# A change to a kernel

A Trainium2 kernel in raw Bass for eight cores. Each change is traced through the code before it is run; then its result is given, and at the end why.

## The inputs

From the reference program:

~~~python
D_MODEL = 1024
BATCH = 8
SEQ = 2048
DEPTH = 2
DEC_BATCH = 1
DEC_SEQ = 16384
CHUNK = 128
D_A = D_MODEL // 2
A_HEAD_DIM = 128
A_HEADS = D_A // A_HEAD_DIM
D_B = D_MODEL // 2
B_GROUP_DIM = 128
B_GROUPS = D_B // B_GROUP_DIM
D_PROJ_AB = 2 * D_A + D_B
D_MIX_AB = D_A + D_B
D_C = D_MODEL
CONV_W = 3
D_FF = ((8 * D_MODEL // 3 + 127) // 128) * 128
N_EVEN = (DEPTH + 1) // 2
N_ODD = DEPTH // 2
EPS = 1e-6
def setup_inputs(seed: int = 0) -> dict:
    key = jax.random.key(seed)
    ks = jax.random.split(key, 20)
    f32 = jnp.float32
    nrm = lambda k, shape, scale: jax.random.normal(k, shape, f32) * scale
    return {
        "x_prompt": jax.random.normal(ks[0], (BATCH, SEQ, D_MODEL), f32),
        "x_sample": jax.random.normal(ks[1], (DEC_BATCH, DEC_SEQ, D_MODEL), f32),
        "norm_mix": 1.0 + nrm(ks[2], (DEPTH, D_MODEL), 0.02),
        "w_in_ab": nrm(ks[3], (N_EVEN, D_MODEL, D_PROJ_AB), D_MODEL ** -0.5),
        "sgu_gain": 1.0 + nrm(ks[4], (N_EVEN, A_HEADS, A_HEAD_DIM), 0.02),
        "w_s": nrm(ks[5], (N_EVEN, A_HEADS, CHUNK, CHUNK), CHUNK ** -0.5),
        "b_s": 1.0 + nrm(ks[6], (N_EVEN, A_HEADS, CHUNK), 0.02),
        "w_out_ab": nrm(ks[7], (N_EVEN, D_MIX_AB, D_MODEL), D_MIX_AB ** -0.5),
        "w_in_c": nrm(ks[8], (N_ODD, D_MODEL, 3 * D_C), D_MODEL ** -0.5),
        "conv_w_c": nrm(ks[9], (N_ODD, CONV_W, D_C), CONV_W ** -0.5),
        "conv_b_c": nrm(ks[10], (N_ODD, D_C), 0.02),
        "w_out_c": nrm(ks[11], (N_ODD, D_C, D_MODEL), D_C ** -0.5),
        "norm_ffn": 1.0 + nrm(ks[12], (DEPTH, D_MODEL), 0.02),
        "w_up": nrm(ks[13], (DEPTH, D_MODEL, 2 * D_FF), D_MODEL ** -0.5),
        "ffn_conv_w": nrm(ks[14], (DEPTH, CONV_W, 2 * D_FF), CONV_W ** -0.5),
        "ffn_conv_b": nrm(ks[15], (DEPTH, 2 * D_FF), 0.02),
        "w_down": nrm(ks[16], (DEPTH, D_FF, D_MODEL), D_FF ** -0.5),
        "final_norm": 1.0 + nrm(ks[17], (D_MODEL,), 0.02),
    }
~~~

## The kernel

This version passes the check below. Parts that the changes do not touch are left out, as marked.

~~~python
import numpy as np
import ml_dtypes
import concourse.bass as bass
import concourse.mybir as mybir
from concourse.bass_utils import run_bass_kernel_spmd
F32 = mybir.dt.float32
BF16 = mybir.dt.bfloat16
AF = mybir.ActivationFunctionType
ALU = mybir.AluOpType
AX = mybir.AxisListType
NPBF = ml_dtypes.bfloat16
D = 1024
# ... lines 13 to 18 left out
TW = 412
# ... lines 20 to 25 left out
HC = 6
EPS = 1e-6
SLABS = ("p", "s")
NST = 3
NBF = 6
# ... lines 31 to 34 left out
for _k in ([("wf", j) for j in range(4)] + [("wv", j) for j in range(4)] + [("wu", j) for j in range(4)]
           + [("wfT", g) for g in range(4)] + [("oab", o) for o in range(8)]
           + [("oc", o) for o in range(8)] + [("cin", j, x) for j in range(8) for x in range(3)]
           + [("up", l, i, x) for l in range(2) for i in range(NFC) for x in range(2)]
           + [("dn", l, g, o) for l in range(2) for g in range(3) for o in range(8)]
           + [("dl", l, h) for l in range(2) for h in range(4)] + [("edg", x) for x in range(2)]):
# ... lines 41 to 51 left out
def build_program():
# ... lines 53 to 76 left out
    WST = [nc.alloc_sbuf_tensor("WST%d" % i, [128, 1024], F32) for i in range(NST)]
    WBF = [nc.alloc_sbuf_tensor("WBF%d" % i, [128, 1024], BF16) for i in range(NBF)]
    SCR = nc.alloc_sbuf_tensor("SCR", [128, 17408 + 12 * TW], BF16)
# ... lines 80 to 99 left out
    BIG = BR[:, :].rearrange("p (c n) -> p c n", c=8)
# ... lines 101 to 105 left out
    SQ = SCR[:, 17408:17408 + 8 * TW].rearrange("p (c n) -> p c n", c=8)
    RS2 = [f32_of(SCR, 17408 + (8 + 2 * i) * TW, TW) for i in range(2)]
    CG, CV, SG = [[f32_of(SCR, 2 * CW * (3 * x + i), CW) for i in range(3)] for x in range(3)]
    HT = [f32_of(SCR, 18 * CW + 2 * TW * i, TW) for i in range(8 - HC)]
    XA = [f32_of(SCR, 9216 + 2048 * i, 1024) for i in range(2)]
    XH = [SCR[:, 13312 + 1024 * i:14336 + 1024 * i] for i in range(2)]
    ZB = [SCR[:, 15360 + 1024 * i:16384 + 1024 * i] for i in range(2)]
    WVU = SCR[:, 0:8192].rearrange("p (w c n) -> p w c n", w=2, c=8)
    TAB = SCR[:, 8192:16384].rearrange("p (t b k) -> p t b k", t=4, b=4)
    PB = [SCR[:, 8192 + 4096 * i:12288 + 4096 * i].rearrange("p (c r k) -> p c r k", c=8, r=2) for i in range(2)]
    T1 = f32_of(SCR, 16384, 512)
    PP = [SCR[:, 17408 + 2048 * i:19456 + 2048 * i] for i in range(2)]
    LOOP = {"p": (BR, 4 * W), "s": (SCR, 8192)}
# ... lines 119 to 121 left out
    YR = [SCR[:, 2048 * i:2048 * i + 2048].rearrange("p (b k) -> p b k", b=4) for i in range(4)]
# ... lines 123 to 131 left out
    wplan, wat = [], {}
    def plan(key, unit, ncols):
        n = sum(1 for w in wplan if w[3] is not None)
        wat[key] = len(wplan)
        wplan.append((key, UNITS[unit], ncols, None if key[0] in ("wv", "wu", "edg") else n))
# ... lines 137 to 140 left out
    def plan_ffn(s, l):
        for g in range(4):
            for n, i in enumerate(GROUPS[g]):
                for x in range(2):
                    plan(("up", s, l, i, x), ("up", l, i, x), 1024)
                if g and n == 1:
                    for o in range(8):
                        plan(("dn", s, l, g - 1, o), ("dn", l, g - 1, o), 768)
        for h in range(4):
            plan(("dl", s, l, h), ("dl", l, h), 1024)
    FRONT_UNITS = {"p": ("wv", "wu", "wf"), "s": ("wfT", "wv", "wu")}
    for s in SLABS:
# ... lines 153 to 155 left out
        if s == "s":
            for x in range(2):
                plan(("edg", s, x), ("edg", x), 1024)
        plan_lin("oab", s)
        plan_ffn(s, 0)
        for j in range(8):
            for x in range(3):
                plan(("cin", s, j, x), ("cin", j, x), 1024)
        plan_lin("oc", s)
        plan_ffn(s, 1)
    NW = len(wplan)
    by_slot = {w[3]: w[0] for w in wplan if w[3] is not None}
    def wslot(key):
        return WBF[wplan[wat[key]][3] % NBF]
# ... lines 170 to 174 left out
    def first_ups(l):
        f = [("up", l, 0, t) for t in range(3)]
        more = [("up", l, 1, t) for t in range(3)]
        for t in (3, 4):
            more += [("up", l, 0, t), ("up", l, 1, t)]
        return f, more
    def lin_to_norm(c, n, m):
        out = [("lin", (c, 0), o, t) for o in range(8) for t in range(3)]
        out += [("mask", m, 0), ("sq", n, 0)]
        hq = []
        for o in range(8):
            for t in (3, 4):
                out.append(("lin", (c, 1), o, t))
                out += hq[:2 if o < 7 else 4]
                del hq[:2 if o < 7 else 4]
            if o in (0, 3, 6):
                k = o // 3
                out += [("ns", n, k), ("rs", n, k)]
                if k < 2:
                    out.append(("sq", n, k + 1))
                hq = [("h", n, k, ch) for ch in range(8)]
        return out + hq + [("sq", n, 3), ("mask", m, 1)]
    def down_to_norm(l, n, m):
        out = []
        for t in range(5):
            for o in range(8):
                out.append(("lin", ("dl", l), o, t))
# ... lines 202 to 209 left out
            if t < 4:
                out.append(("sq", n, t))
        return out
    def ffn_steps(l, first_done):
        out = []
        for g in range(4):
            for k, i in enumerate(GROUPS[g]):
                out += [("up", l, i, t) for t in range(5) if not (first_done and i < 2)]
                if g and k == 1:
                    out += [("lin", ("dn", l, g - 1), o, t) for o in range(8) for t in range(5)]
        return out
    def with_sq4(x, n):
        k = x.index(("rs", n, 3))
        return x[:k + 1] + [("sq", n, 4)] + x[k + 1:]
# ... lines 224 to 230 left out
        for n, st in enumerate(base):
# ... lines 232 to 235 left out
    def uv_tile(s, T):
        nq = UVT[s][T][1]
        out = [("vv", T, 0)]
        before = T > 0
# ... lines 240 to 243 left out
        if before:
            out.append(("sp", T - 1, pq - 1))
            out += [("gt", T - 1, o) for o in range(4)]
# ... lines 247 to 257 left out
    def uv_end(s):
        T = len(UVT[s]) - 1
        nq = UVT[s][T][1]
        return [("sp", T, nq - 2), ("sp", T, nq - 1)] + [("gt", T, o) for o in range(4)]
    def front_p():
        out = [("sq", 4, 0)] + root(0) + [("sq", 4, 1)] + hs(0) + root(1) + [("sq", 4, 2)] + hs(1)
        out += root(2) + [("sq", 4, 3)] + spread(uv_tile("p", 0), hs(2))
        out += root(3) + [("sq", 4, 4)] + spread(uv_tile("p", 1), hs(3))
# ... lines 266 to 278 left out
    def front_s():
        out = [("wp", g, k) for g in range(4) for k in range(4)]
        for G in range(8):
            for p in range(8):
                j = 8 * G + p
                out.append(("zb", j))
# ... lines 285 to 290 left out
        out += [("sq", 4, 5), ("zp", 7)] + root(5) + [("sq", 4, 0)] + hs(5) + root(0) + [("sq", 4, 1)] + hs(0)
        out += root(1) + [("sq", 4, 2)] + root(2) + [("sq", 4, 3)] + spread(uv_tile("s", 0), hs(1) + hs(2))
        out += root(3) + [("sq", 4, 4)] + spread(uv_tile("s", 1), hs(3))
        out += root(4) + spread(uv_tile("s", 2), hs(4)) + uv_tile("s", 3) + uv_tile("s", 4) + uv_end("s")
        return out + [("hz",)]
    def after_front():
# ... lines 297 to 300 left out
        out += with_sq4(norm_tail([("mc", 0, t) for t in range(3)], [("mc", 0, 3), ("mc", 0, 4)], 0), 0)
        out += [("mc", j, t) for j in range(1, 8) for t in range(5)]
# ... lines 303 to 306 left out
        for t in (3, 4):
            out += [("ns", 3, t), ("rs", 3, t)]
            if t == 3:
                out.append(("sq", 3, 4))
            out += [("h", 3, t, c) for c in range(8)]
        return out
    A_SHARE = {"up": 0.9, "dn": 0.7, "mc": 2.9}
    def with_first_stage(steps):
        def room(st):
            if st[0] == "up" and st[2] >= 2:
                return A_SHARE["up"]
            if st[0] == "lin" and st[1][0] == "dn":
                return A_SHARE["dn"]
            if st[0] == "mc" and st[1] >= 1:
                return A_SHARE["mc"]
# ... lines 322 to 324 left out
        for st in steps:
            out.append(st)
            have += room(st)
            while u < 128 and have >= (u + 0.5) * per:
# ... lines 329 to 337 left out
    every_lin = every("lin")
    every_up = every("up")
    every_mc = every("mc")
    every_ns = every("ns")
    every_vv = every("vv")
    every_gt = every("gt")
# ... lines 344 to 350 left out
    S_pool0 = Sig(nc, "pool_memsets", range(6))
# ... lines 352 to 355 left out
    S_win = [Sig(nc, "weights_in%d" % m, range(m, NW, NST), 16) for m in range(NST)]
    S_wbf = Sig(nc, "weights_cast", [k for k in range(NW) if wplan[k][0][0] != "edg"])
# ... lines 358 to 367 left out
    S_gb = Sig(nc, "gate_bias", every("gt"))
    S_gt = Sig(nc, "gate_done", every("gt"))
# ... lines 370 to 410 left out
    S_hd = Sig(nc, "h_low_chunks", every_ns)
    S_hp = Sig(nc, "h_high_chunks", [k for k in every_ns if k[2] < 5])
    S_hg = Sig(nc, "h_high_gain", [k for k in every("h") if k[3] >= HC and k[2] < 5])
# ... lines 414 to 439 left out
    def last_user(key):
        if key[0] == "wf":
            return S_fm[3, 3]
        if key[0] == "wfT":
            return S_wpm[key[2], 3]
        if key[0] == "up":
            return (S_ug, S_uv)[key[4]][(*key[1:4], 4)]
        if key[0] == "cin":
            return S_qm[(*key[1:3], 4)]
        if key[0] == "dn":
            return S_lm[key[1], key[0:1] + key[2:4], key[4], 4]
        if key[0] == "dl":
            return S_lm[key[1], ("dl", key[2]), 2 * key[3] + 1, 4]
        return S_lm[key[1], (key[0], key[2]), key[3], 2 if key[2] == 0 else 4]
    def lin_weight(s, c, o):
        if c[0] == "dn":
            g = GROUPS[c[2]]
            return ("dn", s, c[1], c[2], o), [(i % 8, slice(k * 128, (k + 1) * 128)) for k, i in enumerate(g)]
        if c[0] == "dl":
            b = 128 * (o % 2)
            return ("dl", s, c[1], o // 2), [(i % 8, slice(k * 256 + b, k * 256 + b + 128)) for k, i in enumerate(GROUPS[3])]
        return (c[0], s, c[1], o), [(k, slice(k * 128, (k + 1) * 128)) for k in range(8)]
    lin_bank = {k: n % 6 for n, k in enumerate(every_lin)}
    def x_ready(s, n, t):
# ... lines 464 to 470 left out
        c = [("oab", 0 if t < 3 else 1), ("dl", 0), ("oc", 0 if t < 3 else 1), ("dl", 1)][m]
# ... lines 472 to 478 left out
    def sp_program(e):
        nxt = {"k": 0}
        def weights_to(k):
            while nxt["k"] <= min(k, NW - 1):
                kk = nxt["k"]
                m = kk % NST
                if kk >= NST:
                    if wplan[kk - NST][0][0] == "edg":
                        e.wait_ge(*S_hd["s", 4, 5])
                    else:
                        e.wait_ge(*S_wbf[kk - NST])
                n = wplan[kk][2]
                e.dma_start(out=WST[m][:, 0:n], in_=wpack[wplan[kk][1], :, 0:n]).then_inc(S_win[m].s, 16)
                nxt["k"] += 1
        def x_tile(s, t):
            t0, tn = TT[t]
            if s == "p":
                lo, hi = max(t0, HALO), min(t0 + tn, HALO + 2048)
                e.dma_start(out=X[:, :, lo:hi], in_=xt[s][:, :, lo - HALO:hi - HALO]).then_inc(S_xin[t].s, 16)
            else:
                e.wait_ge(*S_yst[t]["p"])
                e.dma_start(out=X[:, :, t0:t0 + tn], in_=xt[s][:, :, t0:t0 + tn]).then_inc(S_xin[t].s, 16)
        x_tile("p", 0)
        consts = [(gvec[:, :], gvec_d.rearrange("p a b -> p (a b)")), (gain[:, :], gain_d[:, :]),
                  (T1, wsT_d.rearrange("q h p -> q (h p)")), (bias[:, :], bias_d.rearrange("p a b -> p (a b)")),
                  (ccw[:, :], ccw_d.rearrange("p a b -> p (a b)")), (ccb[:, :], ccb_d[:, :]),
                  (fcw[:, :], fcw_d.rearrange("p l a b -> p (l a b)")), (fcb[:, :], fcb_d.rearrange("p l b -> p (l b)")),
                  (CDt[:, :], CD_d.rearrange("p a b -> p (a b)")), (WAt[:, :], WA_d[:, :]),
                  (maskt["p"][:, :], maskd["p"].rearrange("p c m -> p (c m)")),
                  (maskt["s"][:, :], maskd["s"].rearrange("p c m -> p (c m)"))]
        for dst, src in consts:
            e.dma_start(out=dst, in_=src).then_inc(S_const.s, 16)
        x_tile("p", 1)
        weights_to(2)
        x_tile("p", 2)
        weights_to(wat["wv", "p", 3] + 1)
        x_tile("p", 3)
        weights_to(wat["wu", "p", 3])
        x_tile("p", 4)
        e.dma_start(out=SCR[:, 8192:16384], in_=TAB_d[:, :]).then_inc(S_tab.s, 16)
        weights_to(wat["dl", "p", 1, 3])
        e.wait_ge(*S_uv["p", 1, NFC - 1, 4])
        e.dma_start(out=MB, in_=MB_d[:, :]).then_inc(S_mb.s, 16)
        weights_to(wat["wfT", "s", 3])
        e.wait_ge(*S_lm["p", ("dl", 1), 7, 4])
        e.wait_ge(S_zst[0].s, S_zst[0].end)
        e.wait_ge(S_zst[1].s, S_zst[1].end)
        for j in range(NPAIR):
            if j >= 8:
                e.wait_ge(*S_zbm[j - 4])
            elif j >= 4:
                e.wait_ge(*S_zhm[j - 4])
            e.dma_start(out=ZR[j % 4], in_=Zd[j:j + 65:64, 0:128, :].rearrange("r s c -> s r c")).then_inc(S_z[j % 4].s, 16)
            if j == 6:
                weights_to(wat["wu", "s", 3])
            if j in (16, 24, 32, 40, 48):
                x_tile("s", (j - 16) // 8)
        weights_to(wat["dl", "s", 1, 3])
# ... lines 537 to 542 stand in the diff
            if key is None:
                return
            m, nout = up_no[key], CT[key[3]][2]
            e.wait_ge(*S_cgc[key])
            e.activation(out=SG[m % 3][:, 0:nout], in_=CG[m % 3][:, 0:nout], func=AF.Silu).then_inc(S_sg.s, 1)
            late["silu"] = None
        def square(s, n, t):
            tn = norm_cols(t)
            i = ns_no[s, n, t]
            if i:
                e.wait_ge(*S_nmm[every_ns[i - 1]])
            if t == 5:
                for x in range(2):
                    kk = wat["edg", s, x]
                    e.wait_ge(*S_win[kk % NST][kk])
                    ins = e.activation(out=SQ[:, :, 125 * x:125 * x + 125], in_=edge(x), func=AF.Square)
                ins.then_inc(S_nsq.s, 1)
                return
            e.wait_ge(*x_ready(s, n, t))
            if (s, n, t) == ("p", 4, 0):
                e.wait_ge(*S_pool0[5])
            t0 = TT[t][0]
            e.activation(out=SQ[:, :, 0:tn], in_=X[:, :, t0:t0 + tn], func=AF.Square).then_inc(S_nsq.s, 1)
        def inverse_root(s, n, t):
            tn = norm_cols(t)
            i = ns_no[s, n, t]
            R = RS2[i % 2][:, 0:tn]
            e.wait_ge(*S_nmm[s, n, t])
            if i >= 2:
                e.wait_ge(*S_hd[every_ns[i - 2]])
                if every_ns[i - 2][2] < 5:
                    e.wait_ge(*S_hp[every_ns[i - 2]])
            e.activation(out=R, in_=bank(6, tn), func=AF.Ln, bias=epsT[:, 0:1], scale=float(1.0 / D)).then_inc(S_nln.s, 1)
            e.wait_ge(*S_nln[s, n, t])
            e.activation(out=R, in_=R, func=AF.Exp, scale=-0.5).then_inc(S_nrs.s, 1)
        def up(s, l, i, t):
            key = (s, l, i, t)
            m = up_no[key]
            b, nout = 2 * (m % 3), CT[t][2]
            fw = fcw[:, l * 132:(l + 1) * 132].rearrange("p (a b) -> p a b", a=3)
            fb = fcb[:, l * 44:(l + 1) * 44]
            e.wait_ge(*S_ug[key])
            if m >= 3:
                e.wait_ge(*S_sg[every_up[m - 3]])
            e.activation(out=CG[m % 3][:, 0:nout], in_=PS[:, b * 512 + 1:b * 512 + 1 + nout], func=AF.Identity,
                         bias=fb[:, i:i + 1], scale=fw[:, 1, i:i + 1]).then_inc(S_cga.s, 1)
            silu()
            j = NFC + i
# ... lines 591 to 595 left out
            late["silu"] = key
        def mixer_c(s, j, t):
# ... lines 598 to 603 left out
            e.copy(out=CV[sl][:, 0:hn], in_=bank(b, hn)).then_inc(S_qt.s, 1)
# ... lines 605 to 612 left out
            if m >= 2:
                e.wait_ge(*S_vn[every_vv[m - 2]])
            e.activation(out=VV[s][m % 2], in_=bank(1 + m % 2), func=AF.Gelu_apprx_tanh).then_inc(S_vg.s, 1)
            e.wait_ge(*S_vg[s, T, i])
            if m >= 3:
                e.wait_ge(*S_sp[every_vv[m - 3]])
            e.activation(out=VN[s][m % 3], in_=VV[s][m % 2], func=AF.Square, scale=float(128 ** -0.5)).then_inc(S_vsq.s, 1)
        def u_chunk(s, T, o):
            n = 128 * UVT[s][T][1]
            e.wait_ge(*S_um[s, T, o])
            if T:
                e.wait_ge(*S_gt[s, T - 1, o])
            e.activation(out=UU[s][o][:, 0:n], in_=bank(0, n), func=AF.Gelu_apprx_tanh).then_inc(S_ug0.s, 1)
        def copy_f(nb, q):
            if q >= 2:
                e.wait_ge(*S_fm[nb, q])
                if nb:
                    e.wait_ge(*S_rx[nb - 1, 2 * q - 3])
                else:
                    e.wait_ge(*S_gt["p", 3, q - 2])
                e.copy(out=FC[q - 2], in_=bank(4 * (nb % 2) + q)).then_inc(S_fc.s, 1)
        def radix(nb):
            e.wait_ge(*S_rx[nb, 3])
            e.activation(out=YN[:, nb, :], in_=YR[3][:, nb, :], func=AF.Copy, scale=-1.0).then_inc(S_yn.s, 1)
        def d4(g, b):
            if b % 2 == 0:
                e.wait_ge(*S_dm[g, b])
                if g >= 2:
                    e.wait_ge(*S_cm[g - 2, 3])
                e.copy(out=PP[g % 2][:, 512 * b:512 * b + 512], in_=bank(b)).then_inc(S_dea.s, 1)
        def c4(g, b):
            if b == 0:
                e.wait_ge(*S_cm[g, b])
                e.copy(out=BIG[:, 4 + g, 3:1024:4], in_=PS[:, 2048:2304])
                e.copy(out=BIG[:, 4 + g, 2047:1026:-4], in_=PS[:, 2304:2560]).then_inc(S_cea.s, 1)
            if b == 2:
                e.wait_ge(*S_cm[g, b])
                e.copy(out=BIG[:, 4 + g, 4:2049:4], in_=bank(6)).then_inc(S_cea.s, 1)
        def fold(g, k):
            if k % 2 == 0:
                e.wait_ge(*S_wpm[g, k])
                for x in range(2):
                    c = 2 * k + x
                    ins = e.activation(out=WP[:, c, :, g * 128:(g + 1) * 128], in_=fold_out(g, k, x), func=AF.Copy,
                                       scale=gvec[:, 32 + c:33 + c])
                ins.then_inc(S_wpa.s, 1)
        def stage_b(j):
            if j % 2 == 0:
                G, p = j // 8, j % 8
                e.wait_ge(*S_zbm[j])
                if G >= 2:
                    e.wait_ge(*S_zpm[G - 2, 1])
                e.copy(out=PB[G % 2][:, :, :, 32 * p:32 * p + 32], in_=stage_b_out(j)).then_inc(S_zba.s, 1)
        def halo_b(j):
            if j == 3:
                e.wait_ge(*S_zhm[3])
                e.copy(out=phb[:, :], in_=bank(3, 128)).then_inc(S_zhe.s, 1)
        def halo_p():
            e.wait_ge(*S_hpm[0])
            v = PS[:, 1792:1824].rearrange("p (g j x) -> p g j x", g=4, j=4)
            e.copy(out=BIG[:, 4:8, 2051:2054], in_=v[:, :, 0:3, 0]).then_inc(S_hpe.s, 1)
            e.copy(out=BIG[:, 4:8, 0:3], in_=v[:, :, 3:0:-1, 1]).then_inc(S_hpe.s, 1)
        def stage_p(G):
            e.wait_ge(*S_zpm[G, 0])
            stage_p_evict(e.copy, G, 0).then_inc(S_zpa.s, 1)
        def a_load(u):
            if u < 2:
                e.wait_ge(*S_dm[3, 3])
            else:
                e.wait_ge(*S_an[u - 2])
            e.dma_start(out=XA[u % 2], in_=xas[u]).then_inc(S_xa[u % 2].s, 16)
        def a_square(u):
            if u == 0:
                a_load(0)
                a_load(1)
            e.wait_ge(*S_xa[u % 2][u])
            if u >= 2:
                e.wait_ge(*S_am[u - 2])
            e.activation(out=XH[u % 2], in_=XA[u % 2], func=AF.Square, scale=float(D ** -0.5),
                         accum_out=stat[:, 16 + u % 4:17 + u % 4]).then_inc(S_as.s, 1)
        def stage_a(u):
            e.wait_ge(*S_am[u])
            if u >= 2:
                e.wait_ge(*S_zst[u % 2][u - 2])
            e.copy(out=ZB[u % 2], in_=PS[:, 3072:4096]).then_inc(S_ae.s, 1)
            if u + 2 < 128:
                a_load(u + 2)
            e.wait_ge(*S_ae[u])
            e.dma_start(out=Zd[:, u, :], in_=ZB[u % 2]).then_inc(S_zst[u % 2].s, 16)
# ... lines 702 to 711 stand in the diff
                    square(s, *st[1:])
                elif st[0] == "rs":
                    inverse_root(s, *st[1:])
                elif st[0] == "vv":
                    v_chunk(s, *st[1:])
                elif st[0] == "uu":
                    u_chunk(s, *st[1:])
                elif st[0] == "ff":
                    copy_f(*st[1:])
                elif st[0] == "rx":
                    radix(*st[1:])
                elif st[0] == "d4":
                    d4(*st[1:])
                elif st[0] == "c4":
                    c4(*st[1:])
                elif st[0] == "wp":
                    fold(*st[1:])
                elif st[0] == "zb":
                    stage_b(*st[1:])
                elif st[0] == "zh":
                    halo_b(*st[1:])
                elif st[0] == "zp":
                    stage_p(*st[1:])
                elif st[0] == "hp":
                    halo_p()
                elif st[0] == "asq":
                    a_square(*st[1:])
                elif st[0] == "sa":
                    stage_a(*st[1:])
    def edge(x):
        kk = wat["edg", "s", x]
        return WST[kk % NST][:, 0:1000].rearrange("p (c n) -> p c n", c=8)
    def fold_out(g, k, x):
        b = (4 * g + k) % 6
        return PS[:, b * 512 + 256 * x:b * 512 + 256 * x + 256].rearrange("p (r k) -> p r k", r=2)
    def stage_b_out(j):
        return bank(j % 3).rearrange("p (c r k) -> p c r k", c=8, r=2)
    def stage_p_evict(copy, G, h):
        b = 4 + 2 * (G % 2) + h
        v = bank(b).rearrange("p (g j x k) -> p g k j x", g=2, j=8, x=2)
        dst = BIG[:, 4 + 2 * h:6 + 2 * h, 3:2051].rearrange("p g (k n) -> p g k n", n=128)
        copy(out=dst[:, :, :, 8 * G:8 * G + 8], in_=v[:, :, :, :, 0])
        if G:
            return copy(out=dst[:, :, :, 128 - 8 * G:120 - 8 * G:-1], in_=v[:, :, :, :, 1])
        copy(out=dst[:, :, :, 127:120:-1], in_=v[:, :, :, 1:8, 1])
        return copy(out=dst[:, :, :, 64], in_=v[:, :, :, 0, 1])
    def dve_program(e):
# ... lines 759 to 764 left out
        def mask(s, m, side):
            lo = 0 if side == 0 else W - 3
            c = [("oab", side), ("dl", 0), ("oc", side), ("dl", 1)][m]
# ... lines 768 to 770 left out
        def normed(s, n, t, c):
# ... lines 772 to 775 left out
            if t == 5:
# ... lines 777 to 780 left out
                if c == 7:
                    ins.then_inc(S_hd.s, 1)
                return
            if c >= HC:
# ... lines 785 to 787 left out
            if c == HC - 1:
                ins.then_inc(S_hd.s, 1)
        def up(s, l, i, t):
# ... lines 791 to 856 left out
            k = gt_no[s, T, o]
            if k:
                e.wait_ge(*S_gt[every_gt[k - 1]])
            e.scalar_tensor_tensor(out=T1[:, 0:n].rearrange("p (q k) -> p q k", q=nq),
                                   in0=bank(GB[o], n).rearrange("p (q k) -> p q k", q=nq), scalar=gain[:, o:o + 1],
                                   in1=bias[:, 128 * o:128 * o + 128].rearrange("p (x k) -> p x k", x=1
                                                                               ).to_broadcast([128, nq, 128]),
                                   op0=ALU.mult, op1=ALU.add).then_inc(S_gb.s, 1)
            e.wait_ge(*S_gb[s, T, o])
            e.tensor_tensor(out=BIG[:, o, lo:hi], in0=T1[:, i0:i0 + hi - lo], in1=UU[s][o][:, i0:i0 + hi - lo],
                            op=ALU.mult).then_inc(S_gt.s, 1)
        def radix(nb):
            b = 4 * (nb % 2)
            y0, y2, yb, yd = [y[:, nb, :] for y in YR]
            e.wait_ge(*S_fc[nb, 2])
            if nb:
                e.wait_ge(*S_rx[nb - 1, 5])
            e.tensor_tensor(out=TA, in0=bank(b), in1=FC[0], op=ALU.add).then_inc(S_rx.s, 1)
            e.tensor_tensor(out=yb, in0=bank(b), in1=FC[0], op=ALU.subtract).then_inc(S_rx.s, 1)
            e.wait_ge(*S_fc[nb, 3])
            e.tensor_tensor(out=TC, in0=bank(b + 1), in1=FC[1], op=ALU.add).then_inc(S_rx.s, 1)
            e.tensor_tensor(out=yd, in0=bank(b + 1), in1=FC[1], op=ALU.subtract).then_inc(S_rx.s, 1)
            e.wait_ge(*S_rx[nb, 2])
            e.tensor_tensor(out=y0, in0=TA, in1=TC, op=ALU.add).then_inc(S_rx.s, 1)
            e.tensor_tensor(out=y2, in0=TA, in1=TC, op=ALU.subtract).then_inc(S_rx.s, 1)
        def d4(g, b):
            if b % 2 == 1:
                e.wait_ge(*S_dm[g, b])
                if g >= 2:
                    e.wait_ge(*S_cm[g - 2, 3])
                e.tensor_copy(out=PP[g % 2][:, 512 * b:512 * b + 512], in_=bank(b)).then_inc(S_ded.s, 1)
        def c4(g, b):
            if b == 1:
                e.wait_ge(*S_cm[g, b])
                e.tensor_copy(out=BIG[:, 4 + g, 5:1026:4], in_=PS[:, 2560:2816])
                e.tensor_copy(out=BIG[:, 4 + g, 2049:1028:-4], in_=PS[:, 2816:3072]).then_inc(S_ced.s, 1)
            if b == 3:
                e.wait_ge(*S_cm[g, b])
                e.tensor_copy(out=BIG[:, 4 + g, 2050:5:-4], in_=bank(7)).then_inc(S_ced.s, 1)
        def fold(g, k):
            if k % 2 == 1:
                e.wait_ge(*S_wpm[g, k])
                for x in range(2):
                    c = 2 * k + x
                    ins = e.tensor_scalar(out=WP[:, c, :, g * 128:(g + 1) * 128], in0=fold_out(g, k, x),
                                          scalar1=gvec[:, 32 + c:33 + c], scalar2=None, op0=ALU.mult)
                ins.then_inc(S_wpd.s, 1)
        def stage_b(j):
            if j % 2 == 1:
                G, p = j // 8, j % 8
                e.wait_ge(*S_zbm[j])
                if G >= 2:
                    e.wait_ge(*S_zpm[G - 2, 1])
                e.tensor_copy(out=PB[G % 2][:, :, :, 32 * p:32 * p + 32], in_=stage_b_out(j)).then_inc(S_zbd.s, 1)
        def stage_p(G):
            e.wait_ge(*S_zpm[G, 1])
            stage_p_evict(e.tensor_copy, G, 1).then_inc(S_zpd.s, 1)
        e.wait_ge(S_const.s, S_const.end)
        e.tensor_copy(out=wsT[:, :], in_=T1).then_inc(S_wsT.s, 1)
        e.wait_ge(*S_pool0[5])
        for s in SLABS:
            for st in STEPS[s]:
                if st[0] in ("gt", "sp") and late["v"] is not None:
                    v_scale(*late["v"])
                if st[0] == "up":
                    up(s, *st[1:])
                elif st[0] == "lin":
                    linear(s, *st[1:])
                elif st[0] == "mc":
                    mixer_c(s, *st[1:])
                elif st[0] == "h":
                    normed(s, *st[1:])
                elif st[0] == "mask":
                    mask(s, *st[1:])
                elif st[0] == "vv":
                    v_chunk(s, *st[1:])
                elif st[0] == "gt":
                    gate(s, *st[1:])
                elif st[0] == "rx":
                    radix(*st[1:])
                elif st[0] == "d4":
                    d4(*st[1:])
                elif st[0] == "c4":
                    c4(*st[1:])
                elif st[0] == "wp":
                    fold(*st[1:])
                elif st[0] == "zb":
                    stage_b(*st[1:])
                elif st[0] == "zp":
                    stage_p(*st[1:])
    GB = (3, 4, 5, 7)
    def gain_tile(s, n, c):
        if n < 4:
            return HT[c - HC]
        last = wplan[wat["wf" if s == "p" else "wfT", s, 3]][3]
        return WBF[(last + 1 + c - HC) % NBF][:, 0:2 * TW].bitcast(F32)
    def norm_out(n, t, c):
        t0, tn = TT[t]
        if n == 3:
# ... lines 956 to 992 stand in the diff
            if s == "p":
                e.wait_ge(*S_fm[3, 3])
            e.memset(H[:, :, 0:1], 0.0).then_inc(S_hz.s, 1)
            e.memset(H[:, :, 2055:2056], 0.0).then_inc(S_hz.s, 1)
        def normed(s, n, t, c):
            if c < HC or t == 5:
                return
# ... lines 1000 to 1005 stand in the diff
            e.wait_ge(*S_hg[key])
            e.wait_ge(*S_nrs[s, n, t])
            ins = e.tensor_tensor(out=norm_out(n, t, c), in0=tmp,
                                  in1=RS2[ns_no[s, n, t] % 2][:, 0:tn], op=ALU.mult)
            if c == 7:
                ins.then_inc(S_hp.s, 1)
        def store(s, t):
            t0, tn = TT[t]
            lo, hi = max(t0, HALO), min(t0 + tn, HALO + 2048)
            e.wait_ge(*S_hd[s, 3, t])
            e.wait_ge(*S_hp[s, 3, t])
            e.dma_start(out=yout[s][:, :, lo - HALO:hi - HALO], in_=X[:, :, lo:hi]).then_inc(S_yst[t].s, 16)
        def gated(s, l, i, t):
            key = (s, l, i, t)
            m = up_no[key]
            h0, hn, nout = CT[t]
            if t == 0 and i >= 8:
                e.wait_ge(*S_lm[s, ("dn", l, (i - 8) // 6), 7, 4])
            e.wait_ge(*S_sg[key])
            e.wait_ge(*S_cvc[key])
            e.tensor_tensor(out=BIG[:, i % 8, h0:h0 + nout], in0=SG[m % 3][:, 0:nout], in1=CV[m % 3][:, 0:nout],
                            op=ALU.mult).then_inc(S_gm.s, 1)
        def v_chunk(s, T, i):
            m = vv_no[s, T, i]
            ms, rs = stat[:, 4 * (m % 2):4 * (m % 2) + 4], stat[:, 8 + 4 * (m % 2):12 + 4 * (m % 2)]
            e.wait_ge(*S_vms[s, T, i])
            if m >= 2:
                e.wait_ge(*S_vn[every_vv[m - 2]])
            e.tensor_scalar(out=rs, in0=ms, scalar1=EPS, scalar2=None, op0=ALU.add).then_inc(S_vep.s, 1)
            e.wait_ge(*S_vep[s, T, i])
            e.tensor_tensor(out=rs, in0=rs, in1=halfT[:, 0:4], op=ALU.pow).then_inc(S_vrs.s, 1)
        def a_norm(u):
            ms, rs = stat[:, 16 + u % 4:17 + u % 4], stat[:, 20 + u % 4:21 + u % 4]
            e.wait_ge(*S_as[u])
            e.tensor_scalar(out=rs, in0=ms, scalar1=EPS, scalar2=None, op0=ALU.add).then_inc(S_aep.s, 1)
            e.wait_ge(*S_aep[u])
            e.tensor_tensor(out=rs, in0=rs, in1=halfT[:, 0:1], op=ALU.pow).then_inc(S_ars.s, 1)
            e.wait_ge(*S_ars[u])
            e.tensor_scalar(out=XH[u % 2], in0=XA[u % 2], scalar1=rs, scalar2=None, op0=ALU.mult).then_inc(S_an.s, 1)
        def ff_halo():
            e.wait_ge(*S_dm[3, 3])
            e.memset(BIG[:, 4:8, 0:3], 0.0).then_inc(S_bz.s, 1)
            e.memset(BIG[:, 4:8, 2051:2054], 0.0).then_inc(S_bz.s, 1)
        e.memset(X[:, :, 0:3], 0.0).then_inc(S_pool0.s, 1)
        e.memset(X[:, :, 2051:2054], 0.0).then_inc(S_pool0.s, 1)
        e.memset(onesb[:, :], 1.0).then_inc(S_pool0.s, 1)
        e.memset(epsT[:, :], EPS).then_inc(S_pool0.s, 1)
# ... lines 1053 to 1074 stand in the diff
                    edges(s)
                elif st[0] == "asq":
                    a_norm(*st[1:])
    def pe_program(e):
        bank_free = {b: S_pool0[5] for b in range(8)}
        def linear(s, c, o, t):
            key = (s, c, o, t)
            t0, tn = TT[t]
            b = lin_bank[key]
            wkey, rows = lin_weight(s, c, o)
            e.wait_ge(*S_wbf[wat[wkey]])
            e.wait_ge(*bank_free[b])
            if c[0] in ("dn", "dl") and o == 0 and t == 0:
                e.wait_ge(*S_gm[s, c[1], GROUPS[3 if c[0] == "dl" else c[2]][-1], 4])
            if c == ("oab", 0) and o == 0 and t == 0:
                e.wait_ge(*S_gt[s, len(UVT[s]) - 1, 3])
                if s == "p":
                    e.wait_ge(*S_cea[3, 2])
                    e.wait_ge(*S_ced[3, 3])
                    e.wait_ge(*S_bz[1])
                else:
                    e.wait_ge(*S_zpa[7])
                    e.wait_ge(*S_zpd[7])
                    e.wait_ge(*S_hpe[1])
            if c == ("oc", 0) and o == 0 and t == 0:
                e.wait_ge(*S_qo[s, 7, 4])
            for j, (r, w) in enumerate(rows):
                ins = e.matmul(bank(b, tn), lhsT=wslot(wkey)[:, w], rhs=BIG[:, r, t0:t0 + tn],
                               start=(j == 0), stop=(j == len(rows) - 1))
            ins.then_inc(S_lm.s, 1)
            bank_free[b] = S_le[key]
        def norm_sum(s, n, t):
            tn = norm_cols(t)
            e.wait_ge(*S_nsq[s, n, t])
            e.wait_ge(*bank_free[6])
            for c in range(8):
                ins = e.matmul(bank(6, tn), lhsT=onesb[:, :], rhs=SQ[:, c, 0:tn], start=(c == 0), stop=(c == 7))
            ins.then_inc(S_nmm.s, 1)
            bank_free[6] = S_nln[s, n, t]
        def h_ready(s, n, t):
            e.wait_ge(*S_hd[s, n, t])
            e.wait_ge(*S_hp[s, n, t])
            if t == 0 and n == 1:
                e.wait_ge(*S_hz[s, 1])
        def up(s, l, i, t):
            key = (s, l, i, t)
            h0, hn, nout = CT[t]
            if i == 0:
                h_ready(s, 1 + l, t)
            for x, done in ((0, S_ug), (1, S_uv)):
                b = 2 * (up_no[key] % 3) + x
                wkey = ("up", s, l, i, x)
                e.wait_ge(*S_wbf[wat[wkey]])
# ... lines 1128 to 1133 left out
        def mixer_c(s, j, t):
# ... lines 1135 to 1138 left out
            for x, (lo, n) in enumerate([(h0, hn), (h0, hn), (h0 + 1, nout)]):
                b = 3 * (mc_no[key] % 2) + x
                wkey = ("cin", s, j, x)
                e.wait_ge(*S_wbf[wat[wkey]])
# ... lines 1143 to 1149 left out
        def v_chunk(s, T, i):
# ... lines 1151 to 1153 left out
            if i == 0:
                for t in range(UVN[s][T] + 1):
                    h_ready(s, 4, t)
                if s == "s":
                    e.wait_ge(*S_hd[s, 4, 5])
                e.wait_ge(*S_wbf[wat["wu", s, 3]])
# ... lines 1160 to 1185 left out
        def project_f(nb, q):
# ... lines 1187 to 1189 left out
            for c in range(8):
                key = ("wf", "p", c // 2)
                if nb == 0 and q == 0:
                    e.wait_ge(*S_wbf[wat[key]])
# ... lines 1194 to 1237 left out
        def fold(g, k):
            b = (4 * g + k) % 6
            e.wait_ge(*S_wbf[wat["wfT", "s", g]])
            e.wait_ge(*bank_free[b])
            for x in range(2):
                c = 2 * k + x
                ins = e.matmul(PS[:, b * 512 + 256 * x:b * 512 + 256 * x + 256],
                               lhsT=wslot(("wfT", "s", g))[:, c * 128:(c + 1) * 128], rhs=CDt[:, 0:256], start=True, stop=True)
# ... lines 1246 to 1300 left out
        e.wait_ge(*S_pool0[5])
        for s in SLABS:
            for st in STEPS[s]:
                if st[0] == "up":
                    up(s, *st[1:])
                elif st[0] == "lin":
                    linear(s, *st[1:])
                elif st[0] == "mc":
# ... lines 1309 to 1317 left out
                elif st[0] == "gt":
# ... lines 1319 to 1325 left out
                elif st[0] == "wp":
                    fold(*st[1:])
                elif st[0] == "zb":
# ... lines 1329 to 1364 left out
def _mb(core):
# ... lines 1366 to 1369 left out
    def put(dst, j, x, k):
        a = 2 * np.pi * np.mod(s1 * np.mod(k, S_S), S_S) / S_S
        cos, sin = np.cos(a) / np.sqrt(float(S_S)), np.sin(a) / np.sqrt(float(S_S))
        if j == 0:
            dst[:, x, 0, x], dst[:, x, 1, x] = cos, sin
        else:
            sg = 1.0 if x == 0 else -1.0
            dst[:, 0, 0, x], dst[:, 0, 1, x] = cos, sin
            dst[:, 1, 0, x], dst[:, 1, 1, x] = -sg * sin, sg * cos
# ... lines 1379 to 1390 left out
def _pack(w_in_ab, w_out_ab, w_in_c, w_out_c, w_up, w_down):
# ... lines 1392 to 1395 left out
    for j in range(4):
        rows = w_in_ab[256 * j:256 * j + 256]
        put(("wu", j), rows[:, 0:512])
        put(("wv", j), rows[:, 512:1024])
        put(("wf", j), rows[:, 1024:1536])
        put(("wfT", j), np.ascontiguousarray(w_in_ab[:, 1024 + 128 * j:1152 + 128 * j].T))
    for j in range(8):
        put(("oab", j), w_out_ab[:, 128 * j:128 * j + 128])
        put(("oc", j), w_out_c[:, 128 * j:128 * j + 128])
        for x, lo in enumerate((1024, 2048, 0)):
            put(("cin", j, x), w_in_c[:, lo + 128 * j:lo + 128 * j + 128])
    for l in range(2):
        for i in range(NFC):
            for x in range(2):
                put(("up", l, i, x), w_up[l][:, x * DFF + 128 * i:x * DFF + 128 * i + 128])
        for g in range(3):
            rows = w_down[l][GROUPS[g][0] * 128:(GROUPS[g][-1] + 1) * 128]
            for o in range(8):
                put(("dn", l, g, o), rows[:, 128 * o:128 * o + 128])
        rows = w_down[l][GROUPS[3][0] * 128:(GROUPS[3][-1] + 1) * 128]
        for h in range(4):
            put(("dl", l, h), rows[:, 256 * h:256 * h + 256])
    return out
_CACHE = {}
def kernel(x_prompt, x_sample, norm_mix, w_in_ab, sgu_gain, w_s, b_s, w_out_ab,
           w_in_c, conv_w_c, conv_b_c, w_out_c, norm_ffn, w_up, ffn_conv_w, ffn_conv_b, w_down, final_norm):
    f32 = np.float32
    A = lambda a: np.ascontiguousarray(np.asarray(a, dtype=f32))
# ... lines 1424 to 1429 left out
    wp = _pack(A(w_in_ab)[0], A(w_out_ab)[0], A(w_in_c)[0], A(w_out_c)[0], A(w_up), A(w_down))
# ... lines 1431 to 1446 left out
    for j in range(NCORE):
# ... lines 1448 to 1451 left out
        wj = wp.copy()
        for x, lo in enumerate((0, 2179)):
            wj[UNITS["edg", x], :, 0:1000] = chunks(ext[lo:lo + 125]).reshape(128, 1000)
# ... lines 1455 to 1469 left out
~~~

## The check

Each version is built for the chip and then run in the instruction-level simulator with its race detector on. The run must end, and the outputs must be finite and agree with the reference within bounds. A version can fail by a data race, a semaphore race, a deadlock, NaN or inf, wrong values, a read of memory that it has not written, or a refusal by the build. The simulator fills memory that was never written with NaN and refuses most reads of bytes that still belong to an earlier tile.

## Change 1, to the kernel above

~~~diff
--- before.py
+++ after.py
@@ -537,6 +537,37 @@
         for t in range(5):
             e.wait_ge(S_yst[t].s, S_yst[t].end)
     def act_program(e):
+        nxt = {"k": 0}
+        def cast_to(k):
+            while nxt["k"] <= min(k, NW - 1):
+                kk = nxt["k"]
+                key, unit, n, slot = wplan[kk]
+                nxt["k"] += 1
+                if key[0] == "edg":
+                    continue
+                e.wait_ge(*S_win[kk % NST][kk])
+                if key[0] in ("wv", "wu"):
+                    w = 0 if key[0] == "wv" else 1
+                    dst = SCR[:, 4096 * w + 1024 * key[2]:4096 * w + 1024 * key[2] + 1024]
+                else:
+                    if slot >= NBF:
+                        e.wait_ge(*last_user(by_slot[slot - NBF]))
+                    dst = WBF[slot % NBF][:, 0:n]
+                e.copy(out=dst, in_=WST[kk % NST][:, 0:n]).then_inc(S_wbf.s, 1)
+        def casts(s, st):
+            if st[0] == "lin":
+                c, o, t = st[1:]
+                if c[0] == "dl":
+                    if o == 0 and t == 0:
+                        cast_to(wat[lin_weight(s, c, o)[0]] + 5)
+                elif t == 0 or (t == 3 and c[0] != "dn" and c[1] == 1):
+                    cast_to(wat[lin_weight(s, c, o)[0]] + 5)
+            elif st[0] == "up" and st[3] == 0:
+                cast_to(wat["up", s, st[1], st[2], 0] + (3 if st[2] < 2 else 5))
+            elif st[0] == "mc" and st[2] == 0:
+                cast_to(wat["cin", s, st[1], 0] + (2 if st[1] == 0 else 5))
+            elif st[0] == "mc" and st[1] == 0 and st[2] == 2:
+                cast_to(wat["cin", s, 0, 0] + 5)
         late = {"silu": None}
         def silu():
             key = late["silu"]
@@ -702,10 +733,19 @@
         e.wait_ge(S_const.s, S_const.end)
         for s in SLABS:
             for st in STEPS[s]:
+                if st[0] == "lin":
+                    silu()
+                casts(s, st)
+                if st == ("sq", 4, 2) and s == "p":
+                    cast_to(wat["wu", "p", 3])
+                elif st[0] == "gt" and s == "p" and st[1] == 2:
+                    cast_to(wat["wf", "p", st[2]])
+                elif st[0] == "wp" and st[2] == 0:
+                    cast_to(wat["wfT", "s", st[1]])
+                elif st == ("zb", 12):
+                    cast_to(wat["wu", "s", 3])
                 if st[0] == "up":
                     up(s, *st[1:])
-                elif st[0] == "lin":
-                    silu()
                 elif st[0] == "mc":
                     mixer_c(s, *st[1:])
                 elif st[0] == "sq":
@@ -956,37 +996,6 @@
             return X[:, c, t0:t0 + tn]
         return H0[:, c, E0 + t0:E0 + t0 + tn] if n == 4 else H[:, c, 1 + t0:1 + t0 + tn]
     def pool_program(e):
-        nxt = {"k": 0}
-        def cast_to(k):
-            while nxt["k"] <= min(k, NW - 1):
-                kk = nxt["k"]
-                key, unit, n, slot = wplan[kk]
-                nxt["k"] += 1
-                if key[0] == "edg":
-                    continue
-                e.wait_ge(*S_win[kk % NST][kk])
-                if key[0] in ("wv", "wu"):
-                    w = 0 if key[0] == "wv" else 1
-                    dst = SCR[:, 4096 * w + 1024 * key[2]:4096 * w + 1024 * key[2] + 1024]
-                else:
-                    if slot >= NBF:
-                        e.wait_ge(*last_user(by_slot[slot - NBF]))
-                    dst = WBF[slot % NBF][:, 0:n]
-                e.tensor_copy(out=dst, in_=WST[kk % NST][:, 0:n]).then_inc(S_wbf.s, 1)
-        def casts(s, st):
-            if st[0] == "lin":
-                c, o, t = st[1:]
-                if c[0] == "dl":
-                    if o == 0 and t == 0:
-                        cast_to(wat[lin_weight(s, c, o)[0]] + 5)
-                elif t == 0 or (t == 3 and c[0] != "dn" and c[1] == 1):
-                    cast_to(wat[lin_weight(s, c, o)[0]] + 5)
-            elif st[0] == "up" and st[3] == 0:
-                cast_to(wat["up", s, st[1], st[2], 0] + (3 if st[2] < 2 else 5))
-            elif st[0] == "mc" and st[2] == 0:
-                cast_to(wat["cin", s, st[1], 0] + (2 if st[1] == 0 else 5))
-            elif st[0] == "mc" and st[1] == 0 and st[2] == 2:
-                cast_to(wat["cin", s, 0, 0] + 5)
         def edges(s):
             e.wait_ge(*S_vm[s, len(UVT[s]) - 1, UVT[s][-1][1] - 1])
             e.wait_ge(*S_um[s, len(UVT[s]) - 1, 3])
@@ -1000,6 +1009,8 @@
             t0, tn = TT[t]
             key = (s, n, t, c)
             e.wait_ge(*x_ready(s, n, t))
+            if (s, n, t, c) == ("p", 4, 0, HC):
+                e.wait_ge(*S_pool0[5])
             tmp = gain_tile(s, n, c)[:, 0:tn]
             e.tensor_scalar(out=tmp, in0=X[:, c, t0:t0 + tn], scalar1=gvec[:, n * 8 + c:n * 8 + c + 1],
                             scalar2=None, op0=ALU.mult).then_inc(S_hg.s, 1)
@@ -1053,22 +1064,16 @@
         e.memset(halfT[:, :], -0.5).then_inc(S_pool0.s, 1)
         e.memset(BIG[:, 0:4, :], 0.0).then_inc(S_pool0.s, 1)
         e.wait_ge(S_const.s, S_const.end)
-        cast_to(wat["wu", "p", 3])
         for s in SLABS:
             for st in STEPS[s]:
-                casts(s, st)
                 if st[0] == "up":
                     gated(s, *st[1:])
                 elif st[0] == "h":
                     normed(s, *st[1:])
                     if st[1] == 3 and st[3] == 7:
                         store(s, st[2])
-                        if s == "p" and st[2] == 4:
-                            cast_to(wat["wu", "s", 3])
                 elif st[0] == "vv":
                     v_chunk(s, *st[1:])
-                elif st[0] == "gt" and s == "p" and st[1] == 2:
-                    cast_to(wat["wf", "p", st[2]])
                 elif st[0] == "bz":
                     ff_halo()
                 elif st[0] == "hz":
~~~

### Trace

**Step 1. The diff, hunk by hunk.**
- Hunk 1 adds `cast_to` and `casts` to `act_program`. The cast `e.copy(out=dst, in_=WST[kk % NST][:, 0:n])` now runs on ACT. It touches WST (3 slots), WBF (6 slots), SCR columns 0 to 8191, S_win, S_wbf and the `last_user` signals.
- Hunk 2 changes the ACT step loop. `silu()` on "lin" moves to the front, then come `casts(s, st)` and four explicit cast points: `("sq", 4, 2)` of p, "gt" of p with T = 2, `("wp", g, 0)`, and `("zb", 12)`.
- Hunk 3 removes both helpers from `pool_program`.
- Hunk 4 adds `e.wait_ge(*S_pool0[5])` before Pool's first `normed`.
- Hunk 5 removes Pool's cast calls: the one before the loop, `casts`, the one after p's store at t = 4 (up to wu s 3), and the one on "gt".

**Step 2. Operand legality and single producer.** `e.copy` takes fp32 SBUF and writes bf16 SBUF. The Trainium skill's ScalarE pages list a plain copy, and their tables run on bf16 and fp32 alike. S_wbf is incremented only in the new ACT helper once Pool's is gone, in plan order as before, so each index keeps its value. Nothing is illegal here.

**Step 3. Waits that left Pool.** The removed casts carried S_win and `last_user` waits. Does Pool use anything it relied on through them? The first tensor instruction of `normed` reads X and gvec. `x_ready`, the S_const wait and the added S_pool0 wait stand in front of it. The gain tiles of n = 4 lie in WBF slots after wf 3 (p) or wfT 3 (s), which the first oab casts reuse, now from another engine. ACT reaches the oab casts at "lin", after its front steps. Those waited on `S_um`, and PE's `v_chunk` waits `h_ready` on `S_hp`, which Pool raises after its last read of the tile. The order therefore holds across engines.

**Step 4. Front p.** At `("sq", 4, 2)` ACT casts wv 0..3 and wu 0..3. SP has issued x tiles 0 and 1, then `weights_to(2)`, x tile 2, and wv 3 + 1. Load kk = 3 waits on `S_wbf[0]`. Of SP's loads ACT needs only the constants and x tiles 0 and 1 to reach the cast, and SP does not wait before those. Loads and casts then alternate through the three WST slots: cast 0 frees load 3, and so on to wu 3. "gt" with T = 2 casts wf 0..3 into WBF slots 0..3, which are below NBF and need no `last_user`. It flows.

**Step 5. FFN casts.** Could a cast wait for a matmul that needs a later ACT instruction? At `up` with i ≥ 2, t = 0, the +5 reach makes the furthest slot wait for plan entry kk−1. That is up i−1, x = 1, t = 4, or dn 7, t = 4 after a dn block; both are earlier steps. The pending late silu belongs to m−1, and three sets of PSUM banks and CG tiles separate it from reuse. For "lin", `silu()` now runs before `casts`, so the last gate of a group gets its S_sg before ACT waits on `last_user`. For dl at o = 0, t = 0 the reach is the two entries after dl 3, whose slots need ups of i = 21, t = 4, already issued on PE. For `mc` with j ≥ 1, the furthest wait is `S_qm` of (j−1, 4). No cycle shows; part of `norm_tail` is left out, so its exact weave is not printed.

**Step 6. The p to s boundary.** In front s the plan order is `("wfT", "wv", "wu")`. The dl cast of p, layer 1, at o = 0, t = 0 goes to wat[dl 0] + 5, that is dl 0..3, wfT 0 and wfT 1. On ACT, `("wp", 2, 0)` casts wfT 2 and `("wp", 3, 0)` casts wfT 3. No "lin", "up" or "mc" appears in the printed front, so `casts` adds nothing there. The next cast point is `st == ("zb", 12)`, which does wv 0..3 and wu 0..3. Formerly all eight were cast by Pool right after p's last store, with no tie to the zb steps.

**Step 7. SP in the same region.** The loop over j issues `e.dma_start(out=ZR[j % 4], ...)`, and then `if j == 6: weights_to(wat["wu", "s", 3])`. By then loads up to wfT 3 are issued. The trips of this call, with NST = 3:
- wv 0 waits on S_wbf of wfT 1: done.
- wv 1 waits on S_wbf of wfT 2: done at wp 2.
- wv 2 waits on S_wbf of wfT 3: done at wp 3.
- wv 3 waits on S_wbf of wv 0: cast only at ACT's `("zb", 12)`.

SP's sequencer stops there, since a wait on the issuing sequencer comes before dispatch, as the Trainium skill's DMA page says. The DMA for j = 7 and everything after it is not issued.

**Step 8. Can ACT reach `("zb", 12)` without pairs 7 and up?** The step list appends `("zb", j)` with j = 8·G + p ascending, so zb 8 and zb 10 precede zb 12. For even j ACT's `stage_b` begins with `e.wait_ge(*S_zbm[j])`. At j = 8 it waits for PE's matmul over pair 8, whose data lies in ZR[0]. SP issues that DMA only after j = 6 returns. PE itself needs pair 7 first, in ZR[3]. PE's wait on S_z sits in left-out lines, but S_z is what the DMA signals and the version before passes a race detector, so the matmul must follow the load.

**Step 9. Another way out?** Could S_wbf of wv 0 come from elsewhere? Pool no longer casts. DVE and PE never increment it. Could the loads have gone out earlier? The last preceding call is `weights_to(wat["wfT", "s", 3])`, short of wv 0. Could the cast fire earlier? `cast_to(wat["wfT", "s", 3])` stops at wfT 3. The cycle is closed: SP at wv 3 waits for ACT's cast of wv 0; ACT at zb 8 waits for PE; PE waits for pair 7; pair 7 waits for SP.

**Step 10. Remaining places.** The edg tiles hold WST until `S_hd["s", 4, 5]`, and the next ACT cast is at the oab lin, after that norm. It would be fine, but it lies beyond the stall.

**Step 11. Weighing.** Everything up to the s slab's zb steps appears ordered. The cycle of step 9 holds on every schedule, because each engine's stream is fixed and no other increment exists. The forecast is a deadlock in the s front: SP stopped in the j = 6 trip, ACT before zb 12.

Verdict before the run: it deadlocks (chance of passing: 3 in 100).

### Result

The version failed with a data race.

~~~text
RaceCondition: Single-core race (core 0)
WRITE(SCR) without proper synchronization with prior op READ(SCR) which is Pool instruction #747, but this WRITE is only synchronized with Pool instructions through #744.
Prior Instruction I-17025 :  PL TensorTensor out=[dt.float32@XR_set+13558:[[16432, 128], [1, 411]]] in=[dt.float32@SCR_set+3726:[[11176, 128], [1, 411]], dt.float32@SCR_set+10764:[[11176, 128], [1, 411]]] op=AluOpType.mult 
Current Instruction I-5375 : ACT TensorCopy out=[dt.bfloat16@SCR_set+8192:[[22352, 128], [256, 16], [1, 32]]] in=[dt.float32@PS_set:[[4096, 128], [1, 512]]]  update:S[stage_b_evict_act]++1
~~~

## Trying a fix

Pool #747 multiplies HT[0], SCR fp32 3726 to 4136, in `normed` for p, n = 3. ACT's `stage_b` writes PB[0] from bf16 8192, fp32 4096, so they overlap. ACT is ordered only through #744, likely the previous tile's S_hp increment. Formerly Pool cast wfT 2 after its last norm; PE's fold waited for it, and S_zbm passed that order to ACT and DVE. Moving the cast to ACT cut this. A wait in PE's fold for S_hp["p", 3, 4], at wfT 2's first fold, restores it for both evictors and the later wu 3 cast into SCR 7168 to 8191. Step 9's deadlock is separate and remains: wv 3's load needs the cast of wv 0. Casting at zb 7, where ACT evicts nothing, precedes any need for pair 7.

~~~diff
--- before.py
+++ after.py
@@ -743,5 +743,5 @@
                 elif st[0] == "wp" and st[2] == 0:
                     cast_to(wat["wfT", "s", st[1]])
-                elif st == ("zb", 12):
+                elif st == ("zb", 7):
                     cast_to(wat["wu", "s", 3])
                 if st[0] == "up":
@@ -1244,4 +1244,6 @@
             b = (4 * g + k) % 6
             e.wait_ge(*S_wbf[wat["wfT", "s", g]])
+            if g == 2 and k == 0:
+                e.wait_ge(*S_hp["p", 3, 4])
             e.wait_ge(*bank_free[b])
             for x in range(2):
~~~

PE's matmuls for zb follow the new wait, so S_zbm now carries Pool's last HT read to ACT and DVE. Pool's last p norm needs no s step, so that wait can end. At zb 7 ACT has needed pairs 0 to 6 only, and SP can alternate the loads with the casts inside j = 6. The left-out placement of the halo steps and a further ordering once supplied by Pool's casts are the remaining risks; both look small. Chance of passing: 85 in 100.

The patched version passed the check.

The run confirms that the two hunks together pass; the patched version was not run on a chip. The wait in `fold` cures the race. It gives up overlap between Pool's final norm in p and PE's folds from `g == 2`, although of the s steps the zb evictions are the first to write over the tile; waits in both engines' `stage_b` would hold less. The move to `("zb", 7)` was not tested alone, so the deadlock rests on reading the code, and the move's safety rests on left-out step order.

## Why change 1 failed

The rule is from the Trainium skill's overview: engines run in parallel and are ordered only through semaphores. Aliased views of SCR therefore need a chain from Pool's last read to the first zb eviction on each engine. Before the change, S_wbf was such a chain, because Pool raised it for wfT 2 and 3 after its final norm in the p slab and `fold` waits for both. On a chip the write could corrupt the gain tile under the read, giving wrong outputs (not run).

The trace in hindsight. Step 3 asked too little. It asked what Pool itself lost ("Does Pool use anything it relied on through them?"), not which other engines had been held behind Pool by S_wbf. Step 6 then said that Pool had cast the eight wv and wu tiles after p's last store "with no tie to the zb steps", and missed that the same call first cast two wfT tiles. The quoted words are also false of the loads: SP issued those of wv and wu only in the j = 6 trip of the pair loop. Step 11's "Everything up to the s slab's zb steps appears ordered" was never checked against SCR addresses. `HT` starts at `18 * CW`; five tiles over 2054 columns make CW at least about 410, so HT[1] ends beyond 9000, inside `PB[0]`.

The deadlock of steps 7 to 9 still follows from the printed lines and the S_z wait that step 8 inferred. It needs zb 8, while the race is met at zb 0, so no run shows it. The patched version does not have it: `("zb", 7)` casts wv 0 before ACT needs pair 8.

To carry over. When a producer moves to another engine, list every wait on its semaphore and check which of the old engine's unrelated reads and writes it also ordered, by comparing the addresses of aliased scratch views across the phase boundary.
